# A change to a kernel

A Trainium2 kernel in raw Bass. Each change is traced through the code before it is run; then its result is given, and at the end why.

## The inputs

From the reference program:

~~~python
D_MODEL = 1024
BATCH = 1
SEQ = 1024
DEPTH = 1
N_META = 16
NORM_EPS = 1e-6
RWKV_HEADS = 16
RWKV_HEAD_DIM = 64
RWKV_WIDTH = RWKV_HEADS * RWKV_HEAD_DIM
DECAY_LORA = 64
AAA_LORA = 64
GATE_LORA = 128
RWKV_GN_EPS = 64e-5
RWKV_COLS = 3 * RWKV_WIDTH + DECAY_LORA + AAA_LORA + GATE_LORA
DIFF_HEADS = 8
DIFF_HEAD_DIM = 64
DIFF_V_DIM = 2 * DIFF_HEAD_DIM
DIFF_QK_WIDTH = DIFF_HEADS * 2 * DIFF_HEAD_DIM
DIFF_V_WIDTH = DIFF_HEADS * DIFF_V_DIM
DIFF_COLS = 2 * DIFF_QK_WIDTH + DIFF_V_WIDTH
ROPE_THETA = 500000.0
ROPE_DIM = DIFF_HEAD_DIM // 4
Q_BLOCK = 128
GATE_COLS = 2 * D_MODEL
IN_COLS = RWKV_COLS + DIFF_COLS + GATE_COLS
N_GROUPS = 4
EXPERTS_PER_GROUP = 8
N_EXPERTS = N_GROUPS * EXPERTS_PER_GROUP
TOP_K = 2
EXPERT_FF = 512
MOE_BLOCK = 128
kernel_name = 'hybrid_rwkv7_diffattn_hmoe'
~~~

The reference program's inputs, by name, type and shape:

~~~text
x: float32 [1, 1024, 1024]
meta_tokens: float32 [16, 1024]
norm1_w: float32 [1, 1024]
w_in: float32 [1, 1024, 8448]
rwkv_mu: float32 [1, 3328]
rwkv_w0: float32 [1, 1024]
rwkv_w2: float32 [1, 64, 1024]
rwkv_a0: float32 [1, 1024]
rwkv_a2: float32 [1, 64, 1024]
rwkv_g2: float32 [1, 128, 1024]
rwkv_k_k: float32 [1, 1024]
rwkv_k_a: float32 [1, 1024]
rwkv_r_k: float32 [1, 16, 64]
rwkv_ln_w: float32 [1, 1024]
rwkv_ln_b: float32 [1, 1024]
q_norm_w: float32 [1, 64]
k_norm_w: float32 [1, 64]
lambda_q1: float32 [1, 64]
lambda_k1: float32 [1, 64]
lambda_q2: float32 [1, 64]
lambda_k2: float32 [1, 64]
diff_subln_w: float32 [1, 128]
w_branch_rwkv: float32 [1, 1024, 1024]
w_branch_diff: float32 [1, 1024, 1024]
w_out: float32 [1, 1024, 1024]
norm2_w: float32 [1, 1024]
router_group_w: float32 [1, 1024, 4]
router_group_b: float32 [1, 4]
router_expert_w: float32 [1, 1024, 32]
router_expert_b: float32 [1, 32]
expert_w_gate: float32 [1, 32, 1024, 512]
expert_w_up: float32 [1, 32, 1024, 512]
expert_w_down: float32 [1, 32, 512, 1024]
~~~

## The kernel

This version passes the check below. Parts that the changes do not touch are left out, as marked.

~~~python
import math
from contextlib import ExitStack
import numpy as np
import concourse.bass as bass
from concourse import mybir
F32 = mybir.dt.float32
F32R = mybir.dt.float32r
I32 = mybir.dt.int32
BF16 = mybir.dt.bfloat16
U32 = mybir.dt.uint32
ALU = mybir.AluOpType
ACT = mybir.ActivationFunctionType
AX = mybir.AxisListType
META, SEQ, D = 16, 1024, 1024
T = META + SEQ
TT = 104
NT = T // TT
TC = 52
# ... lines 19 to 21 left out
RH, RD = 16, 64
# ... lines 23 to 26 left out
DH, DD = 8, 64
# ... lines 28 to 30 left out
OPEN = 16
# ... lines 32 to 38 left out
    for _ in range(n):
        nc.tensor.matmul(out, c.ident[:], c.ident[:], start=True, stop=True)
class Chain:
    def __init__(self, eng, sem, start=0):
        self.eng, self.sem, self.n = eng, sem, start
# ... lines 44 to 47 left out
def scope(nc, st):
    def sb(name, shape, dt=F32):
        return st.enter_context(nc.sbuf_tensor(name, shape, dt))
    def ps(name, shape):
        return st.enter_context(nc.psum_tensor(name, shape, F32))
    sems = []
    def sem(name, first=OPEN):
        sems.append((nc.alloc_semaphore(name), first))
        return sems[-1][0]
    def begin():
        nc.all_engine_barrier()
        opening = [(x, first) for x, first in sems if first]
        for n, (x, first) in enumerate(opening):
            (nc.gpsimd, nc.tensor, nc.vector, nc.scalar)[n % 4].sem_inc(x, first)
        return st.enter_context(nc.Block())
    st.callback(lambda: nc.clear_and_free_semaphores([x for x, _ in sems]))
    return sb, ps, sem, begin
def constants(nc, c):
    with ExitStack() as st:
        sb, ps, sem, begin = scope(nc, st)
        zeroed = sem("ident_zeroed")
        block = begin()
        @block.gpsimd
        def _(pool):
            nc.gpsimd.memset(c.eps[:], EPS).then_inc(zeroed, 1)
            nc.gpsimd.memset(c.ident[:], 0.0).then_inc(zeroed, 1)
            pool.wait_ge(zeroed, 2 + OPEN)
            nc.gpsimd.affine_select(out=c.ident[:], in_=c.ident[:], compare_op=ALU.not_equal, fill=1.0,
                                    base=0, pattern=[[-1, 128]], channel_multiplier=1).then_inc(zeroed, 1)
            pool.wait_ge(zeroed, 3 + OPEN)
def norm1(nc, c):
    with ExitStack() as st:
        sb, ps, sem, begin = scope(nc, st)
# ... lines 81 to 90 left out
        u_done, t_done, high, low = sem("n1_u_done"), sem("n1_t_done"), sem("n1_high"), sem("n1_low")
        padded, early_in = sem("n1_padded"), sem("n1_early_in")
        block = begin()
        here = lambda t: slice(t * TT, (t + 1) * TT)
        @block.gpsimd
        def _(pool):
            for x in (c.uH, c.uL):
                nc.gpsimd.memset(x[:, :, T:TP].bitcast(F32), 0.0).then_inc(padded, 1)
            pool.wait_ge(padded, 2 + OPEN)
# ... lines 100 to 102 left out
        def _(sp):
            sp.dma_start(h[0:META, 0, :], c.meta_tokens).then_inc(h_in[0], 16)
            sp.dma_start(h[META:TT, 0, :], c.x[0, 0:TT - META, :]).then_inc(h_in[0], 16)
            sp.dma_start(w[:], c.norm1_w.to_broadcast([TT, D])).then_inc(w_in, 16)
            for t in range(1, NT):
                sp.dma_start(h[:, t, :], c.x[0, t * TT - META:(t + 1) * TT - META, :]).then_inc(h_in[t], 16)
            w_v = c.w_in.rearrange("o (p k) f -> p (o k) f", k=KD)
            for j in range(2):
                lora = 3 * D + 128 * j
                sp.dma_start(c.fw[:, j], w_v[:, :, lora:lora + 128]).then_inc(early_in, 16)
            sp.wait_ge(early_in, 32 + OPEN)
        @block.scalar
        def _(act):
            def spread(t):
                act.wait_ge(h_in[t], (32 if t == 0 else 16) + OPEN)
                nc.scalar.activation(sq[:], h[:, t, :], ACT.Square, accum_out=ms[:, t:t + 1]).then_inc(sq_done, 1)
                act.wait_ge(sq_done, t + 1 + OPEN)
                nc.scalar.activation(rs[:, t:t + 1], ms[:, t:t + 1], ACT.Sqrt, bias=c.eps[0:TT, :], scale=1.0 / D).then_inc(rs_done, 1)
            spread(0)
            spread(1)
            for t in range(NT):
                if t + 2 < NT:
                    spread(t + 2)
                act.wait_ge(t_done, t + 1 + OPEN)
                nc.scalar.copy(wide(c.uH, t), turned(t)).then_inc(high, 1)
        @block.vector
        def _(dve):
# ... lines 130 to 138 left out
            for t in range(NT):
# ... lines 140 to 142 left out
                nc.vector.tensor_tensor(wide(c.uL, t), turned(t), wide(c.uH, t), ALU.subtract).then_inc(low, 1)
            dve.wait_ge(low, NT + OPEN)
        @block.tensor
        def _(pe):
            for t in range(NT):
                pe.wait_ge(u_done, t + 1 + OPEN)
                if t >= 4:
                    pe.wait_ge(low, t - 3 + OPEN)
                for k in range(KD):
                    last = nc.tensor.transpose(pt[:, t % 4, k // 4, (k % 4) * TT:(k % 4 + 1) * TT],
                                               h[:, t, k::KD], c.ident[0:TT, 0:TT])
                last.then_inc(t_done, 1)
# ... lines 155 to 159 left out
def project_recurrent(nc, c):
    with ExitStack() as st:
        sb, ps, sem, begin = scope(nc, st)
# ... lines 163 to 166 left out
        wH = sb("pf_wH", [128, 2, KD, 128], F32R)
# ... lines 168 to 192 left out
        wa = sb("pf_wa", [128, 2, 128])
# ... lines 194 to 200 stand in the diff
        high = [sem(f"pf_high{s}") for s in range(2)]
        low = [sem(f"pf_low{s}") for s in range(2)]
# ... lines 203 to 209 stand in the diff
        KINDS = ("wa", "g", "ss", "bs")
# ... lines 211 to 215 left out
        block = begin()
        half = lambda h: slice(64 * h, 64 * h + 64)
# ... lines 218 to 230 left out
        def share(n):
# ... lines 232 to 235 left out
            return q(m, p), rest[:, m, p:p + 1]
# ... lines 237 to 243 stand in the diff
                tt(kh[:], kp[:], Pi[:], ALU.mult).then_inc(prep_pool, 1)
                pool.wait_ge(prep_dve, dv(p, "kk"))
                pool.wait_ge(wide_read["wa"], 6 * p + 6 + OPEN)
                if p > 0:
                    pool.wait_ge(stored[BHAT], 16 * p + OPEN)
                tt(b_[:], kk[:], a[:, p % 2, :], ALU.mult).then_inc(prep_pool, 1)
                pool.wait_ge(prep_pool, po(p, "b"))
                tt(b_[:], b_[:], Pi[:], ALU.mult).then_inc(prep_pool, 1)
        @block.sync
        def _(sp):
            row = lambda ap: ap.rearrange("o (f p) -> (o f) p", p=128)
            mu = c.rwkv_mu
            def load(n):
                s = n % 2
                if n >= 2:
                    sp.wait_ge(low[s], n // 2 + OPEN)
# ... lines 260 to 276 left out
            for j, src in enumerate((mu[:, 0:D], mu[:, D:2 * D], mu[:, 2 * D:3 * D], c.rwkv_w0, c.rwkv_a0,
                                     c.rwkv_k_k, c.rwkv_k_a, c.rwkv_r_k.rearrange("o h d -> o (h d)"))):
                sp.dma_start(rows_[NF * j:NF * j + NF, :], row(src)).then_inc(consts, 16)
# ... lines 280 to 283 left out
            sp.dma_start(rows_[NF * NP:NF * NP + 2, :], row(mu[:, 3 * D:RWKV_COLS])).then_inc(consts, 16)
# ... lines 285 to 294 stand in the diff
                for k, js in ((4, (KHAT,)), (5, (KAP, RHAT)), (6, (VAL, GATED, BHAT, BONUS))):
# ... lines 296 to 303 left out
                store(NF - 1, x)
# ... lines 305 to 311 stand in the diff
        @block.tensor
        def _(pe):
# ... lines 314 to 354 left out
            def multiply(n):
                s = n % 2
                p, slot = pair_of(n)
                pe.wait_ge(low[s], n // 2 + 1 + OPEN)
# ... lines 359 to 387 left out
        def _(act):
# ... lines 389 to 430 left out
            def gate(p):
# ... lines 432 to 468 left out
        def _(dve):
            tt, ts, stt = nc.vector.tensor_tensor, nc.vector.tensor_scalar, nc.vector.scalar_tensor_tensor
# ... lines 471 to 474 left out
            def mix(n):
                p, j = pair_of(n)
                dve.wait_ge(evicted, n + 1 + OPEN)
                dst = lo[:, j, :] if p < 0 else (mk, mr, v)[j][:]
                if p > 0 and j == 1:
                    dve.wait_ge(wide_done["bs"], 3 * p + OPEN)
                if p > 0 and j == 2:
                    dve.wait_ge(stored[VAL], 16 * p + OPEN)
                tt(dst, xs[:, n % 2, 0:T], xo[:, n % 2, 0:T], ALU.add).then_inc(mixed, 1)
# ... lines 484 to 573 left out
def project_heads(nc, c):
    NB = 2 * D // 512
    G = 512 // DD
    with ExitStack() as st:
        sb, ps, sem, begin = scope(nc, st)
        w = c.hw
        wH = sb("ph_wH", [128, 2, KD, 512], F32R)
# ... lines 581 to 599 left out
        low = sem("ph_low")
# ... lines 601 to 614 left out
        block = begin()
# ... lines 616 to 618 left out
        UNITS = [(blk, t) for blk in range(NB + 2) for t in range(TILES[blk])]
        QK = sum(TILES[:NB])
        rows = lambda t: TS if t < NS else META
# ... lines 622 to 625 left out
        def _(sp):
            for j, src in enumerate((c.q_norm_w, c.k_norm_w)):
                sp.dma_start(nw[:, j, :], src.to_broadcast([TS, DD])).then_inc(tables, 16)
            sp.dma_start(cos[:], c.rope_cos).then_inc(tables, 16)
            sp.dma_start(sin[:], c.rope_sin).then_inc(tables, 16)
            for j in range(2):
                sp.dma_start(c.gw[:, j], w_v[:, :, GATE_COL + 128 * j:GATE_COL + 128 * j + 128]).then_inc(early_in, 16)
            for blk in range(1, NB + 2):
                at = DIFF_COL + 512 * blk
                for k in range(KD):
                    sp.wait_ge(low, KD * (blk - 1) + k + 1 + OPEN)
                    sp.dma_start(w[:, k], w_v[:, k, at:at + 512]).then_inc(w_ready[k], 16)
            sp.wait_ge(early_in, 32 + OPEN)
        def multiply(pe, b, t, slot, blk=None):
# ... lines 640 to 677 left out
        def _(act):
            def stage(x):
                blk, t = UNITS[x]
# ... lines 681 to 748 left out
        def _(pool):
            pool.wait_ge(tables, 64 + OPEN)
            ch = Chain(pool, rope_step)
            for x, (blk, t) in enumerate(UNITS[:QK]):
                n = rows(t)
                pool.wait_ge(normed, x + 1 + OPEN)
                q3 = qn[0:n, x % 2, :].rearrange("p (g d) -> p g d", g=G)
                h = ROPE // 2
                cs = cos[0:n, t, :].unsqueeze(1).to_broadcast([n, G, ROPE])
                sn = sin[0:n, t, :].unsqueeze(1).to_broadcast([n, G, ROPE])
                ch(nc.gpsimd.tensor_tensor(ra[0:n], q3[:, :, 0:ROPE], cs, ALU.mult))
                ch(nc.gpsimd.tensor_tensor(rb[0:n, :, 0:h], q3[:, :, h:ROPE], sn[:, :, 0:h], ALU.mult))
                ch(nc.gpsimd.tensor_tensor(rb[0:n, :, h:ROPE], q3[:, :, 0:h], sn[:, :, h:ROPE], ALU.mult))
                nc.gpsimd.tensor_tensor(q3[:, :, 0:ROPE], ra[0:n], rb[0:n], ALU.add).then_inc(roped, 1)
                pool.wait_ge(roped, x + 1 + OPEN)
def attention(nc, c):
    with ExitStack() as st:
        sb, ps, sem, begin = scope(nc, st)
# ... lines 767 to 789 left out
        wH = sb("at_wH", [128, 2, KD, 128], F32R)
        wL = sb("at_wL", [128, 2, KD, 128], F32R)
        gev = sb("at_gev", [128, 2, 512])
        bank = ps("at_bank", [128, 8 * 512])
# ... lines 794 to 797 left out
        mask_made, cleared = sem("at_mask_made"), sem("at_cleared")
# ... lines 799 to 803 left out
        mixed = sem("at_mixed")
# ... lines 805 to 815 left out
        block = begin()
# ... lines 817 to 841 left out
        def _(sp):
# ... lines 843 to 846 left out
            def load(h):
# ... lines 848 to 852 left out
                rows = c.vD.rearrange("n p d -> (n p) d")[:, h * 128:(h + 1) * 128]
# ... lines 854 to 887 left out
        def _(pool):
            nc.gpsimd.memset(v[:, :, 0, :], 0.0).then_inc(cleared, 1)
            nc.gpsimd.memset(a[:, :, 0:LEAD], 0.0).then_inc(cleared, 1)
            nc.gpsimd.memset(maskf[:], 0.0).then_inc(mask_made, 1)
            pool.wait_ge(mask_made, 1 + OPEN)
            nc.gpsimd.affine_select(out=maskf[:], in_=maskf[:], compare_op=ALU.is_ge, fill=-3.0e38,
                                    base=0, pattern=[[-1, TS]], channel_multiplier=1).then_inc(mask_made, 1)
# ... lines 895 to 1006 left out
            def mix(u):
                s, m = u % 2, keys(u)
                dve.wait_ge(exped, 2 * u + 2 + OPEN)
                ch(nc.vector.reciprocal(rden[:, u % 4, :], den[:, u % 4, :]))
                ch(nc.vector.tensor_scalar(rel[:, s:s + 1], rden[:, u % 4, 1:2], den[:, u % 4, 0:1], nlam[:], ALU.mult, ALU.mult))
                if u >= 2:
                    dve.wait_ge(pv_done, u - 1 + OPEN)
                nc.vector.scalar_tensor_tensor(out=a[:, s, LEAD:LEAD + m], in0=e[:, s, 1, 0:m],
                                               scalar=rel[:, s:s + 1], in1=e[:, s, 0, 0:m],
                                               op0=ALU.mult, op1=ALU.add).then_inc(mixed, 1)
# ... lines 1017 to 1090 left out
PX = 64 + TC
# ... lines 1092 to 1099 left out
    rows = src.rearrange("o (d e h p) f -> e p (o d) h f", e=2, h=2, p=RD)
# ... lines 1101 to 1103 left out
def rwkv(nc, c):
    with ExitStack() as st:
        sb, ps, sem, begin = scope(nc, st)
# ... lines 1107 to 1131 left out
        G = sb("rw_G", [128, 2, 2, TC])
# ... lines 1133 to 1135 left out
        S = sb("rw_S", [128, 2, 2, RD])
        SP = sb("rw_SP", [128, 2, RD])
        bank = ps("rw_bank", [128, 8, 512])
# ... lines 1139 to 1145 left out
        block = begin()
        mm, tr = nc.tensor.matmul, nc.tensor.transpose
        half = lambda h: slice(64 * h, 64 * h + 64)
        here = lambda h: slice(64 * h, 64 * h + TC)
# ... lines 1150 to 1389 left out
        def _(act):
            def solve(ch, n):
# ... lines 1392 to 1394 left out
                two = bank[0:PX, bx, 0:2 * TC].rearrange("p (e t) -> p e t", e=2)
# ... lines 1396 to 1449 left out
            zero = lambda b, n: nc.scalar.mul(bank[:, b, 0:n], c.eps[:].to_broadcast([128, n]), 0.0)
# ... lines 1451 to 1494 left out
        def _(dve):
            tt, ts = nc.vector.tensor_tensor, nc.vector.tensor_scalar
# ... lines 1497 to 1567 left out
NE = NG * EG
FF = 512
SLOTS = 128
OVER = 2 * SEQ // (SLOTS + 1)
NBLK = NE + OVER
BIG = 1.0e30
TS = 128
NS = SEQ // TS
# ... lines 1576 to 1579 left out
def merge_branches(nc, c):
    with ExitStack() as st:
        sb, ps, sem, begin = scope(nc, st)
# ... lines 1583 to 1592 left out
        wH = sb("mb_wH", [128, 2, KD, 128], F32R)
# ... lines 1594 to 1596 left out
        bank = ps("mb_bank", [128, 8, 512])
# ... lines 1598 to 1605 left out
        w_high, w_low = sem("mb_w_high"), sem("mb_w_low")
        o_squared, ms_done, rs_done, ri_done = (sem("mb_" + n) for n in ("o_squared", "ms_done", "rs_done", "ri_done"))
        o_normed, o_turned, o_high, o_low = (sem("mb_o_" + n) for n in ("normed", "turned", "high", "low"))
        product, opened, gated, summed = sem("mb_product"), sem("mb_opened"), sem("mb_gated"), sem("mb_summed")
        block = begin()
# ... lines 1611 to 1665 left out
        def _(pool):
            pool.wait_ge(*normed("mean"))
            nc.gpsimd.tensor_tensor(Y, Y, over_heads(0), ALU.subtract).then_inc(n_pool, 1)
            pool.wait_ge(*normed("rin"))
            nc.gpsimd.tensor_tensor(Yq, Y, over_heads(3), ALU.mult).then_inc(n_pool, 1)
        @block.tensor
        def _(pe):
            def rows(q, k, parts=(0, 1)):
                aH, aL = (yH, yL) if q < KD else (oH, oL)
                for n in parts:
                    cols = slice(n * 512, (n + 1) * 512)
                    last = three(nc, bank[:, 2 * (q % 2) + n, :], wH[:, q % 2, k, :], wL[:, q % 2, k, :],
                                 aH[:, k, cols], aL[:, k, cols], k == 0, k == KD - 1)
                if k == KD - 1 and n == 1:
                    last.then_inc(product, 1)
# ... lines 1681 to 1812 left out
        def _(dve):
# ... lines 1814 to 1837 left out
            def gate(q):
# ... lines 1839 to 1910 left out
def output_and_route(nc, c):
    NR = NG + NE
    with ExitStack() as st:
        sb, ps, sem, begin = scope(nc, st)
# ... lines 1915 to 1926 left out
        bank = ps("or_bank", [128, 8, 512])
# ... lines 1928 to 1941 left out
        h_out = [sem(f"or_h_out{s}") for s in range(2)]
        u_out = [sem(f"or_u_out{s}") for s in range(2)]
        first_high, first_low = sem("or_first_high"), sem("or_first_low")
        block = begin()
        @block.sync
        def _(sp):
            for s in range(2):
                sp.dma_start(h[:, s, :], c.x[0, s * TS:(s + 1) * TS, :]).then_inc(h_in[s], 16)
            sp.dma_start(n2[:], c.norm2_w.to_broadcast([TS, D])).then_inc(w_in, 16)
            sp.dma_start(wr[:, :, 0:NG], c.router_group_w.rearrange("o (k p) e -> p (o k) e", p=128)).then_inc(w_in, 16)
            sp.dma_start(wr[:, :, NG:NR], c.router_expert_w.rearrange("o (k p) e -> p (o k) e", p=128)).then_inc(w_in, 16)
            sp.dma_start(c.bias[:, 0:NG], c.router_group_b.to_broadcast([TS, NG])).then_inc(early_in, 16)
            sp.dma_start(c.bias[:, NG:], c.router_expert_b.to_broadcast([TS, NE])).then_inc(early_in, 16)
            for t in range(NS):
                s, m = t % 2, t // 2
                if 2 <= t < 5:
                    sp.dma_start(c.wx[0][:, t - 2].rearrange("p (k f) -> p k f", k=KD if t < 4 else FF // 128),
                                 expert_weights(c, 0)[t - 2]).then_inc(early_in, 16)
                if t >= 2:
                    sp.wait_ge(normed, t - 1 + OPEN)
# ... lines 1962 to 1968 stand in the diff
                sp.wait_ge(h_out[s], 16 * NS // 2 + OPEN)
# ... lines 1970 to 1972 left out
        def _(pool):
            nc.gpsimd.iota(c.iota[:], pattern=[[1, SLOTS]], base=0, channel_multiplier=0,
# ... lines 1975 to 1981 stand in the diff
            pool.wait_ge(made, 5 + OPEN)
            nc.gpsimd.affine_select(out=c.lt[:], in_=c.lt[:], compare_op=ALU.is_gt, fill=0.0, base=0,
                                    pattern=[[1, TS]], channel_multiplier=-1).then_inc(made, 1)
            pool.wait_ge(made, 6 + OPEN)
# ... lines 1986 to 2031 left out
        def _(dve):
            def m_split(t):
                dve.wait_ge(m_high, t + OPEN)
                nc.vector.tensor_tensor(mL[:, t % 2], c.mT[:, :, t * TS:(t + 1) * TS], mH[:, t % 2], ALU.subtract).then_inc(m_low, 1)
            ch = Chain(dve, vec)
            for j in range(4):
                ks = slice(2 * j, 2 * j + 2)
                dve.wait_ge(first_high, j + 1 + OPEN)
                nc.vector.tensor_tensor(mL[:, 0, ks], c.mT[:, ks, 0:TS], mH[:, 0, ks], ALU.subtract).then_inc(first_low, 1)
# ... lines 2041 to 2058 left out
        def _(act):
            def m_split(t):
                if t >= 2:
                    act.wait_ge(product, t - 1 + OPEN)
                nc.scalar.copy(mH[:, t % 2], c.mT[:, :, t * TS:(t + 1) * TS]).then_inc(m_high, 1)
            def move(t):
                s = t % 2
                act.wait_ge(turned, t + 1 + OPEN)
                nc.scalar.copy(uT[:, s, :].rearrange("p (b n) -> p b n", b=2), bank[:, 4:6, :]).then_inc(moved, 1)
            def keep(t):
                act.wait_ge(logits, t + 1 + OPEN)
                nc.scalar.copy(c.logits[:, t, :], bank[:, 6, 0:NR]).then_inc(kept, 1)
            for j in range(4):
                ks = slice(2 * j, 2 * j + 2)
                nc.scalar.copy(mH[:, 0, ks], c.mT[:, ks, 0:TS]).then_inc(first_high, 1)
            m_split(1)
            for t in range(NS):
# ... lines 2076 to 2081 left out
                nc.scalar.activation(rs[:, s:s + 1], ms[:, s:s + 1], ACT.Sqrt, bias=c.eps[:],
                                     scale=1.0 / D).then_inc(rs_done, 1)
# ... lines 2084 to 2093 left out
def experts(nc, c):
    with ExitStack() as st:
# ... lines 2096 to 2101 stand in the diff
        xTL = sb("ex_xTL", [128, 2, KD, SLOTS], F32R)
        sg = sb("ex_sg", [SLOTS, FF])
        hid = sb("ex_hid", [SLOTS, FF])
# ... lines 2105 to 2107 left out
        wH = sb("ex_wH", [128, 2, KD * FF], F32R)
        wL = sb("ex_wL", [128, 2, KD * FF], F32R)
        bank = ps("ex_bank", [128, 8, 512])
# ... lines 2111 to 2125 stand in the diff
        GATE_BANK = (2, 7)
        EARLY = 6
        UP_BANK = 3
        G, U, DN = range(3)
        rank = lambda j, n: 3 * n + (-1, 1, 3)[j]
        ORANK = 3 * NE
        raw = lambda j, s: c.wx[s][:, j]
# ... lines 2133 to 2139 stand in the diff
            n, (flat, used) = math.prod(shape), rooms[t]
            rooms[t][1] += n
# ... lines 2142 to 2147 left out
        oh1, oh2 = scratch(Y, NS, NE), scratch(Y, NS, NE)
        sm = scratch(Y, 10, NS)
# ... lines 2150 to 2155 stand in the diff
        def _(sp):
            def reload(j, s, n, r):
                sp.wait_ge(w_low, 2 * r + 2 + OPEN)
# ... lines 2159 to 2169 left out
            reload(U, 0, n, rank(U, n))
            reload(G, 1, n + 1, rank(G, n + 1))
# ... lines 2172 to 2181 stand in the diff
            def overflow(n):
                if n == OVER:
                    return
                sp.reg_load(used, c.over[0:1, 1, n:n + 1])
                with sp.If_ne(used, 0):
                    sp.reg_load(expert, c.over[0:1, 0, n:n + 1])
                    sp.wait_ge(w_low, 2 * (ORANK + 3 * n) + OPEN)
# ... lines 2189 to 2193 left out
        @block.gpsimd
        def _(pool):
# ... lines 2196 to 2206 stand in the diff
                if n == OVER:
                    return
                pool.reg_load(used, c.over[0:1, 1, n:n + 1])
# ... lines 2210 to 2215 stand in the diff
            nc.tensor.matmul(out, aH, bH, start=first, stop=False)
            nc.tensor.matmul(out, aL, bH, start=False, stop=False)
            return nc.tensor.matmul(out, aH, bL, start=False, stop=last)
        def turn_x(pe, s, n, times):
            pe.wait_ge(gathered[s], 16 * times + 16)
# ... lines 2221 to 2223 left out
            last.then_inc(x_turned, 1)
        def into_hidden(pe, out, s, r, w, ks=range(KD)):
            for k in ks:
                if k % 4 == 0:
                    pe.wait_ge(w_low, 2 * r + k // 4 + 1 + OPEN)
                last = three(out, xTH[:, s, k, :], xTL[:, s, k, :], wH[:, w, k * FF:(k + 1) * FF],
                             wL[:, w, k * FF:(k + 1) * FF], k == 0, k == KD - 1)
                if k % 4 == 3:
                    last.then_inc(w_used, 1)
        def gate(pe, s, n, r, w, ks=range(KD)):
            if ks[0] == 0:
                pe.wait_ge(x_low, n + 1 + OPEN)
                pe.wait_ge(mixed, n - 1 + OPEN)
            into_hidden(pe, bank[:, GATE_BANK[s], :], s, r, w, ks)
        def up(pe, s, n, r, w):
            pe.wait_ge(mixed, n + OPEN)
            into_hidden(pe, bank[:, UP_BANK, :], s, r, w)
        def turn_h(pe, n):
            pe.wait_ge(mixed, n + 1 + OPEN)
            for k in range(FK):
                last = nc.tensor.transpose(bank[:, 4, k * 128:(k + 1) * 128], hid[:, k::FK], c.ident[:])
# ... lines 2245 to 2251 stand in the diff
                    for o in range(2):
                        cols = slice(k * D + o * 512, k * D + (o + 1) * 512)
                        last = three(bank[:, 5 + o, :], hTH[:, k, :], hTL[:, k, :], wH[:, w, cols], wL[:, w, cols],
                                     k == 0, k == FK - 1)
                last.then_inc(w_used, 1)
        def place(pe):
# ... lines 2258 to 2263 left out
            nc.tensor.matmul(PC, c.ones[:], pre[:, NS - 1, :], start=False, stop=True).then_inc(ranked, 1)
            keep_awake(nc, c, bank[:, UP_BANK, 0:128], 42)
            for n in range(2 * NS):
                if n % NS == 0:
# ... lines 2268 to 2273 stand in the diff
            keep_awake(nc, c, bank[:, UP_BANK, 0:128], 26)
            turn_x(pe, 0, 0, 0)
            keep_awake(nc, c, bank[:, UP_BANK, 0:128], 8)
# ... lines 2277 to 2282 stand in the diff
                    gate(pe, 1 - s, n + 1, rank(G, n + 1), s, range(EARLY))
                    turn_h(pe, n)
                    gate(pe, 1 - s, n + 1, rank(G, n + 1), s, range(EARLY, KD))
# ... lines 2286 to 2312 left out
        def _(act):
            def high(j, s, h, r, w, times, free):
                act.wait_ge(w_in[j][s], 16 * (times + s) + OPEN)
                act.wait_ge(w_used, free + OPEN)
                part = slice(h * HALF, (h + 1) * HALF)
                nc.scalar.copy(wH[:, w, part], raw(j, s)[:, part]).then_inc(w_high, 1)
            def split(j, s, h, r, w, times):
                high(j, s, h, r, w, times, 2 * (r - 2) + h + 1)
            def move_x(s, n):
                act.wait_ge(x_turned, n + 1 + OPEN)
                nc.scalar.copy(xTH[:, s].rearrange("p (b k) t -> p b (k t)", b=2), bank[:, 0:2, :]).then_inc(x_high, 1)
# ... lines 2324 to 2339 stand in the diff
            nc.scalar.activation(ge, ge, ACT.Exp).then_inc(g_exp, 1)
# ... lines 2341 to 2351 left out
            with act.Fori(0, NE // 2 - 1) as i:
                for s in range(2):
# ... lines 2354 to 2356 left out
                    split(U, 1 - s, 1, rank(U, n + 1), s, i + s)
                    open_gate(1 - s, n + 1, rank(G, n + 1))
# ... lines 2359 to 2365 stand in the diff
            split(U, 1, 0, rank(U, n + 1), 0, i)
# ... lines 2367 to 2377 stand in the diff
                if n == OVER:
                    return
                act.reg_load(used, c.over[0:1, 1, n:n + 1])
                with act.If_ne(used, 0):
# ... lines 2382 to 2385 left out
                    for h in range(2):
                        high(U, 0, h, r + 1, 1, n + NE // 2, 2 * r)
                    for h in range(2):
# ... lines 2389 to 2401 stand in the diff
                dve.wait_ge(w_high, 2 * r + h + 1 + OPEN)
                part = slice(h * HALF, (h + 1) * HALF)
                nc.vector.tensor_tensor(wL[:, w, part], raw(j, s)[:, part], wH[:, w, part], ALU.subtract).then_inc(w_low, 1)
            def low_x(s, n):
                dve.wait_ge(x_high, n + 1 + OPEN)
                flat = lambda t: t[:, s].rearrange("p (b k) t -> p b (k t)", b=2)
                nc.vector.tensor_tensor(flat(xTL), bank[:, 0:2, :], flat(xTH), ALU.subtract).then_inc(x_low, 1)
            def low_h(n):
                dve.wait_ge(h_high, n + 1 + OPEN)
# ... lines 2411 to 2422 stand in the diff
                over_g = lambda a: a.unsqueeze(2).to_broadcast([TS, NS, NG])
                over_e = lambda a: a.unsqueeze(2).to_broadcast([TS, NS, NE])
                iot = lambda n: c.iota[:, 0:n].unsqueeze(1).to_broadcast([TS, NS, n])
# ... lines 2426 to 2435 left out
                tt(ge, gl, over_g(r(M_)), ALU.subtract).then_inc(shifted, 1)
# ... lines 2437 to 2446 left out
                dve.sem_inc(o_ready, 1)
                tt(r(DF), r(M2), r(M1), ALU.subtract).then_inc(shifted, 1)
# ... lines 2449 to 2468 left out
                two = [TS, 2 * NS, NB2]
# ... lines 2470 to 2485 left out
                ch(ts(r(DEN), r(E2), 1.0, None, ALU.add))
                ch(tt(r(DEN), r(DEN), r(GSUM), ALU.mult))
# ... lines 2488 to 2495 stand in the diff
                ob = sg[:, 0:OVER * NE].rearrange("p (o e) -> p o e", o=OVER)
                of = hid[:, 0:2 * OVER].rearrange("p (a o) -> p a o", a=2)
# ... lines 2498 to 2502 left out
                ch(ts(of[:, 0, :], of[:, 0, :], float(NE - 1), None, ALU.min))
                nc.vector.tensor_copy(c.over[:], of[0:1, :, :]).then_inc(over_ready, 1)
                dve.wait_ge(over_ready, 1 + OPEN)
# ... lines 2506 to 2511 stand in the diff
            low_x(1, 1)
            for h in range(2):
                low(G, 1, h, rank(G, 1), 0)
# ... lines 2515 to 2541 stand in the diff
                    return
                dve.reg_load(used, c.over[0:1, 1, n:n + 1])
                with dve.If_ne(used, 0):
                    r = ORANK + 3 * n
                    low_x(0, n + NE)
                    for j in range(3):
                        for h in range(2):
# ... lines 2549 to 2587 stand in the diff
    c.meta_tokens = ins["meta_tokens"]
# ... lines 2589 to 2623 left out
    c.out = out
# ... lines 2625 to 2633 stand in the diff
    with ExitStack() as st:
        sb = lambda name, shape, dt=F32: st.enter_context(nc.sbuf_tensor(name, shape, dt))
        c.ident = sb("ident", [128, 128])
# ... lines 2637 to 2643 stand in the diff
        constants(nc, c)
        with ExitStack() as st2:
# ... lines 2646 to 2661 left out
        with ExitStack() as st2:
# ... lines 2663 to 2670 left out
            if upto >= 5:
# ... lines 2672 to 2678 left out
                if upto >= 6:
                    output_and_route(nc, c)
        with ExitStack() as st2:
# ... lines 2682 to 2689 stand in the diff
    ang = np.arange(T, dtype=np.float32)[:, None] * freq[None, :].astype(np.float32)
# ... lines 2691 to 2724 left out
~~~

## The check

Each version is built for the chip and then run in the instruction-level simulator with its race detector on. The run must end, and the outputs must be finite and agree with the reference within bounds. A version can fail by a data race, a semaphore race, a deadlock, NaN or inf, wrong values, a read of memory that it has not written, or a refusal by the build. The simulator fills memory that was never written with NaN and refuses most reads of bytes that still belong to an earlier tile.

## Change 1, to the kernel above

~~~diff
--- before.py
+++ after.py
@@ -194,7 +194,6 @@
         g2 = sb("pf_g2", [128, 2, 128])
         ones = sb("pf_ones", [128, 128])
         ones_row = sb("pf_ones_row", [128, TC])
-        zero = sb("pf_zero", [SLOTS, D])
         acc = ps("pf_acc", [128, 2, 3, 512])
         wide = ps("pf_wide", [128, 2, 512])
         w_ready = [sem(f"pf_w_ready{s}") for s in range(2)]
@@ -203,7 +202,7 @@
         product = [sem(f"pf_product{s}") for s in range(2)]
         evicted = sem("pf_evicted")
         mixed, gate_out = sem("pf_mixed"), sem("pf_gate_out")
-        zeroed, cleared, head_in = sem("pf_zeroed"), sem("pf_cleared"), sem("pf_head_in")
+        head_in = sem("pf_head_in")
         consts, par_turned, par_read, made = sem("pf_consts"), sem("pf_par_turned"), sem("pf_par_read"), sem("pf_made")
         lora = sem("pf_lora")
         wa_in, g2_in = [sem(f"pf_wa_in{z}") for z in range(2)], [sem(f"pf_g2_in{z}") for z in range(2)]
@@ -237,7 +236,6 @@
         @block.gpsimd
         def _(pool):
             tt = nc.gpsimd.tensor_tensor
-            nc.gpsimd.memset(zero[:], 0.0).then_inc(zeroed, 1)
             for p in range(NF):
                 pool.wait_ge(prep_act, ac(p, "Pi"))
                 pool.wait_ge(prep_dve, dv(p, "kp"))
@@ -285,10 +283,6 @@
             load_lora(0)
             load_lora(1)
             for n in range(2, NTILE + 1):
-                if n == 8:
-                    sp.wait_ge(zeroed, 1 + OPEN)
-                    for x in range(NE, NBLK):
-                        sp.dma_start(c.yD[x * SLOTS:(x + 1) * SLOTS, :], zero[:]).then_inc(cleared, 16)
                 load(n)
                 if n == NTILE:
                     sp.dma_start(c.hw[:], w_v[:, :, DIFF_COL:DIFF_COL + 512]).then_inc(head_in, 16)
@@ -305,7 +299,6 @@
             sp.wait_ge(evicted, LASTG + 1 + OPEN)
             sp.dma_start(c.pT[RT + GT - 1, :, META:], xs[:, LASTG % 2, 1 + META:1 + T]).then_inc(gate_out, 16)
             sp.wait_ge(gate_out, 16 + OPEN)
-            sp.wait_ge(cleared, 16 * OVER + OPEN)
             sp.wait_ge(head_in, 16 + OPEN)
             for j in range(7):
                 sp.wait_ge(stored[j], 16 * NF + OPEN)
@@ -1962,7 +1955,7 @@
                     sp.wait_ge(h_out[s], 16 * m + OPEN)
                     sp.dma_start(h[:, s, :], c.x[0, t * TS:(t + 1) * TS, :]).then_inc(h_in[s], 16)
                 sp.wait_ge(added, t + 1 + OPEN)
-                sp.dma_start(c.h2D[t], h[:, s, :]).then_inc(h_out[s], 16)
+                sp.dma_start(c.out[0, t * TS:(t + 1) * TS, :], h[:, s, :]).then_inc(h_out[s], 16)
                 sp.wait_ge(normed, t + 1 + OPEN)
                 sp.dma_start(c.u2D[t * TS:(t + 1) * TS, :], u[:, s, :]).then_inc(u_out[s], 16)
             for s in range(2):
@@ -1975,7 +1968,7 @@
                            allow_small_or_imprecise_dtypes=True).then_inc(made, 1)
             nc.gpsimd.iota(c.thr[:], pattern=[[0, NE], [SLOTS, 8]], base=SLOTS, channel_multiplier=0,
                            allow_small_or_imprecise_dtypes=True).then_inc(made, 1)
-            nc.gpsimd.iota(c.tid[:], pattern=[[TS, NS]], base=0, channel_multiplier=1,
+            nc.gpsimd.iota(c.tid[:], pattern=[[TS, NS]], base=SEQ, channel_multiplier=1,
                            allow_small_or_imprecise_dtypes=True).then_inc(made, 1)
             nc.gpsimd.memset(c.ones[:], 1.0).then_inc(made, 1)
             nc.gpsimd.memset(c.lt[:], 1.0).then_inc(made, 1)
@@ -2096,6 +2089,9 @@
         sb, ps, sem, begin = scope(nc, st)
         NB2 = NBLK + NBLK % 2
         idx = sb("ex_idx", [SLOTS, NB2], U32)
+        to = sb("ex_to", [SLOTS, NB2], U32)
+        pad = sb("ex_pad", [SLOTS, NB2])
+        share = sb("ex_share", [SLOTS, NB2])
         inc = sb("ex_inc", [128, NE])
         x = sb("ex_x", [SLOTS, 2, D])
         xTH = sb("ex_xTH", [128, 2, KD, SLOTS], F32R)
@@ -2111,15 +2107,15 @@
         gathered = [sem(f"ex_gathered{s}", 0) for s in range(2)]
         w_in = [[sem(f"ex_w{j}_in{s}") for s in range(2)] for j in "gud"]
         w_high, w_low, w_used = sem("ex_w_high"), sem("ex_w_low"), sem("ex_w_used")
-        over_stored, rows_in = sem("ex_over_stored"), sem("ex_rows_in")
+        rows_in, scattered = sem("ex_rows_in", 0), sem("ex_scattered", 0)
+        share_split, shared, share_ready, to_ready = (sem("ex_" + k) for k in ("share_split", "shared", "share_ready", "to_ready"))
         vec, shifted, g_exp, e2_exp = sem("ex_vec"), sem("ex_shifted"), sem("ex_g_exp"), sem("ex_e2_exp")
         o_ready, ranked, placed, found, idx_ready = (sem("ex_" + k) for k in ("o_ready", "ranked", "placed", "found", "idx_ready"))
         over_ready = sem("ex_over_ready")
         x_turned, x_high, x_low = sem("ex_x_turned"), sem("ex_x_high"), sem("ex_x_low")
-        opened, silu, mixed = sem("ex_opened"), sem("ex_silu"), sem("ex_mixed")
+        silu, mixed = sem("ex_silu"), sem("ex_mixed")
         h_turned, h_high, h_low = sem("ex_h_turned"), sem("ex_h_high"), sem("ex_h_low")
-        y_moved = sem("ex_y_moved")
-        y_out = [sem(f"ex_y_out{s}") for s in range(2)]
+        y_added = sem("ex_y_added")
         block = begin()
         FK = FF // 128
         HALF = KD * FF // 2
@@ -2133,7 +2129,7 @@
         def load(sp, j, s, e):
             sp.dma_start(raw(j, s).rearrange("p (k f) -> p k f", k=KD if j < 2 else FK),
                          expert_weights(c, e)[j]).then_inc(w_in[j][s], 16)
-        PR, PC, PI = bank[:, 4, 0:NS * NE], bank[:, 5, 0:NE], bank[:, 6, 0:NB2]
+        PR, PC, PI, PS = bank[:, 4, 0:NS * NE], bank[:, 5, 0:NE], bank[:, 6, 0:NB2], bank[:, 6, 64:64 + NB2]
         rooms = [[t[:].rearrange("p s d -> p (s d)"), 0] for t in (x, y)]
         X, Y = 0, 1
         def scratch(t, *shape):
@@ -2150,6 +2146,8 @@
         sf, blk = scratch(Y, 3, 2 * NS), scratch(Y, 2 * NS, NB2)
         here = wL[:, 1, 0:2 * NS * SLOTS].rearrange("p (n r) -> p n r", r=SLOTS)
         there = wL[:, 1, 2 * NS * SLOTS:2 * NS * (SLOTS + NB2)].rearrange("p (n b) -> p n b", b=NB2)
+        shH, shL = (wH[:, 1, h * 2 * NS * NB2:(h + 1) * 2 * NS * NB2].rearrange("p (n b) -> p n b", b=NB2) for h in range(2))
+        gH, gL = (wH[:, 1, 4 * NS * NB2 + h * 2 * NS:4 * NS * NB2 + (h + 1) * 2 * NS] for h in range(2))
         M_, GSUM, GI, M1, I1, M2, I2, DF, E2, DEN = range(10)
         WHOLE = 1.5 * 2.0 ** 23
         @block.sync
@@ -2172,10 +2170,6 @@
             reload(DN, 0, n, rank(DN, n))
             reload(U, 1, n + 1, rank(U, n + 1))
             reload(DN, 1, n + 1, rank(DN, n + 1))
-            sp.wait_ge(w_low, 2 * rank(U, NE - 1) + 2 + OPEN)
-            sp.dma_start(c.wx[1][:, 0:2].rearrange("p a w -> p (a w)").rearrange("p (n d) -> p n d", d=D),
-                         c.h2D.rearrange("n p d -> p n d")).then_inc(rows_in, 16)
-            sp.wait_ge(rows_in, 16 + OPEN)
             sp.wait_ge(over_ready, 1 + OPEN)
             expert = sp.alloc_register("ex_sp_expert")
             used = sp.alloc_register("ex_sp_used")
@@ -2196,11 +2190,29 @@
             def gather(n):
                 s = n % 2 if n < NE else 0
                 pool.indirect_dma_start(x[:, s, :], None, c.u2D, bass.IndirectOffsetOnAxis(ap=idx[:, n:n + 1], axis=0)).then_inc(gathered[s], 16)
+            def rows(n):
+                pool.indirect_dma_start(y[:, n % 2, :], None, c.out[0], bass.IndirectOffsetOnAxis(ap=idx[:, n:n + 1], axis=0)).then_inc(rows_in, 16)
+            def scatter(n):
+                pool.wait_ge(y_added, n + 1 + OPEN)
+                pool.indirect_dma_start(c.out[0], bass.IndirectOffsetOnAxis(ap=to[:, n:n + 1], axis=0), y[:, n % 2, :], None,
+                                        bounds_check=SEQ - 1, oob_is_err=False).then_inc(scattered, 16)
+                pool.wait_ge(scattered, 16 * n + 16)
             pool.wait_ge(idx_ready, 1 + OPEN)
+            gather(0)
+            gather(1)
+            pool.wait_ge(share_split, 1 + OPEN)
+            pool.wait_ge(to_ready, 1 + OPEN)
+            rows(0)
+            for n in range(2, 4):
+                pool.wait_ge(x_turned, n - 1 + OPEN)
+                gather(n)
             for n in range(NE):
-                if n >= 2:
-                    pool.wait_ge(x_turned, n - 1 + OPEN)
-                gather(n)
+                if n + 4 < NE:
+                    pool.wait_ge(x_turned, n + 3 + OPEN)
+                    gather(n + 4)
+                scatter(n)
+                if n + 1 < NE:
+                    rows(n + 1)
             pool.wait_ge(over_ready, 1 + OPEN)
             used = pool.alloc_register("ex_pool_used")
             def overflow(n):
@@ -2210,6 +2222,8 @@
                 with pool.If_ne(used, 0):
                     pool.wait_ge(x_turned, n + NE + OPEN)
                     gather(n + NE)
+                    rows(n + NE)
+                    scatter(n + NE)
                     overflow(n + 1)
             overflow(0)
         def three(out, aH, aL, bH, bL, first, last):
@@ -2245,7 +2259,7 @@
             last.then_inc(h_turned, 1)
         def project(pe, n, r, w):
             pe.wait_ge(h_low, n + 1 + OPEN)
-            pe.wait_ge(y_moved, n + OPEN)
+            pe.wait_ge(y_added, n + OPEN)
             for h in range(2):
                 pe.wait_ge(w_low, 2 * r + h + 1 + OPEN)
                 for k in range(2 * h, 2 * h + 2):
@@ -2268,6 +2282,11 @@
                     pe.wait_ge(placed, n // NS + 1 + OPEN)
                 last = nc.tensor.matmul(PI, here[:, n, :], there[:, n, :], start=(n == 0), stop=(n == 2 * NS - 1))
             last.then_inc(found, 1)
+            pe.wait_ge(share_split, 1 + OPEN)
+            for n in range(2 * NS):
+                nc.tensor.matmul(PS, here[:, n, :], shH[:, n, :], start=(n == 0), stop=False)
+                last = nc.tensor.matmul(PS, here[:, n, :], shL[:, n, :], start=False, stop=(n == 2 * NS - 1))
+            last.then_inc(shared, 1)
         @block.tensor
         def _(pe):
             place(pe)
@@ -2277,6 +2296,7 @@
             gate(pe, 0, 0, 0, 0)
             turn_x(pe, 1, 1, 0)
             up(pe, 0, 0, rank(U, 0), 1)
+            pe.wait_ge(share_ready, 1 + OPEN)
             with pe.Fori(0, NE // 2 - 1) as i:
                 for s in range(2):
                     n = 2 * i + s
@@ -2324,16 +2344,10 @@
             def open_gate(s, n, r):
                 act.wait_ge(w_used, 2 * r + 2 + OPEN)
                 act.wait_ge(mixed, n + OPEN)
-                nc.scalar.activation(sg[:], bank[:, GATE_BANK[s], :], ACT.Sigmoid).then_inc(opened, 1)
+                nc.scalar.activation(sg[:], bank[:, GATE_BANK[s], :], ACT.Silu).then_inc(silu, 1)
             def move_h(n):
                 act.wait_ge(h_turned, n + 1 + OPEN)
                 nc.scalar.copy(hTH[:].rearrange("p k t -> p (k t)"), bank[:, 4, :]).then_inc(h_high, 1)
-            def move_y(s, n, times, r):
-                act.wait_ge(w_used, 2 * r + 2 + OPEN)
-                act.wait_ge(y_out[s], 16 * times + OPEN)
-                nc.scalar.copy(y[:, s, :].rearrange("p (o f) -> p o f", o=2), bank[:, 5:7, :]).then_inc(y_moved, 1)
-                act.wait_ge(y_moved, n + 1 + OPEN)
-                act.dma_start(c.yD[bass.ds(n * SLOTS, SLOTS), :], y[:, s, :]).then_inc(y_out[s], 16)
             for h in range(2):
                 split(G, 0, h, 0, 0, 0)
             act.wait_ge(shifted, 1 + OPEN)
@@ -2359,7 +2373,6 @@
                     move_x(s, n + 2)
                     for h in range(2):
                         split(G, s, h, rank(G, n + 2), 1 - s, i + 1)
-                    move_y(s, n, i, rank(DN, n))
                     for h in range(2):
                         split(DN, 1 - s, h, rank(DN, n + 1), s, i + s)
             n, i = NE - 2, NE // 2 - 1
@@ -2367,11 +2380,9 @@
             move_h(n)
             split(U, 1, 1, rank(U, n + 1), 0, i)
             open_gate(1, n + 1, rank(G, n + 1))
-            move_y(0, n, i, rank(DN, n))
             for h in range(2):
                 split(DN, 1, h, ORANK - 1, 1, i)
             move_h(n + 1)
-            move_y(1, n + 1, i, ORANK - 1)
             act.wait_ge(over_ready, 1 + OPEN)
             used = act.alloc_register("ex_act_used")
             def overflow(n):
@@ -2389,13 +2400,8 @@
                         high(DN, 0, h, r + 2, 0, n + NE // 2, 2 * r + 2)
                     open_gate(0, n + NE, r)
                     move_h(n + NE)
-                    move_y(0, n + NE, n + NE // 2, r + 2)
-                    act.wait_ge(y_out[0], 16 * (n + NE // 2 + 1) + OPEN)
-                    act.sem_inc(over_stored, 1)
                     overflow(n + 1)
             overflow(0)
-            for s in range(2):
-                act.wait_ge(y_out[s], 16 * NE // 2 + OPEN)
         @block.vector
         def _(dve):
             def low(j, s, h, r, w):
@@ -2411,12 +2417,16 @@
                 flat = lambda t: t[:].rearrange("p k t -> p (k t)")
                 nc.vector.tensor_tensor(flat(hTL), bank[:, 4, :], flat(hTH), ALU.subtract).then_inc(h_low, 1)
             def mix(s, n, r):
-                dve.wait_ge(opened, n + 1 + OPEN)
+                dve.wait_ge(silu, n + 1 + OPEN)
                 dve.wait_ge(h_turned, n + OPEN)
-                nc.vector.tensor_tensor(hid[:], bank[:, GATE_BANK[s], :], sg[:], ALU.mult).then_inc(silu, 1)
-                dve.wait_ge(silu, n + 1 + OPEN)
                 dve.wait_ge(w_used, 2 * r + 2 + OPEN)
-                nc.vector.tensor_tensor(hid[:], bank[:, UP_BANK, :], hid[:], ALU.mult).then_inc(mixed, 1)
+                nc.vector.tensor_tensor(hid[:], bank[:, UP_BANK, :], sg[:], ALU.mult).then_inc(mixed, 1)
+            def add_y(n, r):
+                dve.wait_ge(w_used, 2 * r + 2 + OPEN)
+                dve.wait_ge(rows_in, 16 * n + 16)
+                row = y[:, n % 2, :].rearrange("p (o f) -> p o f", o=2)
+                nc.vector.scalar_tensor_tensor(out=row, in0=bank[:, 5:7, :], scalar=share[:, n:n + 1], in1=row,
+                                               op0=ALU.mult, op1=ALU.add).then_inc(y_added, 1)
             def route():
                 tt, ts, red = nc.vector.tensor_tensor, nc.vector.tensor_scalar, nc.vector.tensor_reduce
                 ch = Chain(dve, vec)
@@ -2488,8 +2498,17 @@
                 ch(nc.vector.reciprocal(c.gate[:, 0, :], r(DEN)))
                 ch(tt(c.gate[:, 1, :], c.gate[:, 0, :], r(E2), ALU.mult))
                 dve.wait_ge(found, 1 + OPEN)
-                nc.vector.tensor_copy(idx[:], PI).then_inc(idx_ready, 1)
-                ch(nc.vector.tensor_copy(c.sidx[:].rearrange("p j t -> p (j t)"), sf[:, 0, :]))
+                ts(idx[:], PI, float(SEQ), -float(SEQ), ALU.max, ALU.add).then_inc(idx_ready, 1)
+                gates = c.gate[:].rearrange("p j t -> p (j t)")
+                per = lambda a: a.unsqueeze(2).to_broadcast(two)
+                ch(nc.vector.tensor_copy(gH, gates))
+                ch(tt(gL, gates, gH, ALU.subtract))
+                ch(tt(shH, blk, per(gH), ALU.mult))
+                ch(tt(shL, blk, per(gL), ALU.mult))
+                dve.sem_inc(share_split, 1)
+                ch(ts(pad[:], PI, 1.0, 4.0 * SEQ, ALU.is_lt, ALU.mult))
+                nc.vector.scalar_tensor_tensor(out=to[:], in0=PI, scalar=-float(SEQ), in1=pad[:],
+                                               op0=ALU.add, op1=ALU.add).then_inc(to_ready, 1)
                 return ch
             def spill(ch):
                 ts, tt = nc.vector.tensor_scalar, nc.vector.tensor_tensor
@@ -2506,6 +2525,8 @@
             ch = route()
             for h in range(2):
                 low(G, 0, h, 0, 0)
+            dve.wait_ge(shared, 1 + OPEN)
+            nc.vector.tensor_copy(share[:], PS).then_inc(share_ready, 1)
             low_x(0, 0)
             for h in range(2):
                 low(U, 0, h, rank(U, 0), 1)
@@ -2515,27 +2536,30 @@
             low(DN, 0, 0, rank(DN, 0), 1)
             mix(0, 0, rank(U, 0))
             low(DN, 0, 1, rank(DN, 0), 1)
-            with dve.Fori(0, NE // 2 - 1) as i:
-                for s in range(2):
-                    n = 2 * i + s
-                    low_h(n)
-                    for h in range(2):
-                        low(U, 1 - s, h, rank(U, n + 1), s)
-                    low_x(s, n + 2)
-                    for h in range(2):
-                        low(G, s, h, rank(G, n + 2), 1 - s)
-                    low(DN, 1 - s, 0, rank(DN, n + 1), s)
-                    mix(1 - s, n + 1, rank(U, n + 1))
-                    low(DN, 1 - s, 1, rank(DN, n + 1), s)
+            dve.wait_ge(share_ready, 1 + OPEN)
+            for n in range(NE - 2):
+                s = n % 2
+                low_h(n)
+                for h in range(2):
+                    low(U, 1 - s, h, rank(U, n + 1), s)
+                low_x(s, n + 2)
+                for h in range(2):
+                    low(G, s, h, rank(G, n + 2), 1 - s)
+                add_y(n, rank(DN, n))
+                low(DN, 1 - s, 0, rank(DN, n + 1), s)
+                mix(1 - s, n + 1, rank(U, n + 1))
+                low(DN, 1 - s, 1, rank(DN, n + 1), s)
             n = NE - 2
             low_h(n)
             for h in range(2):
                 low(U, 1, h, rank(U, n + 1), 0)
             low(DN, 1, 0, ORANK - 1, 1)
+            add_y(n, rank(DN, n))
             mix(1, n + 1, rank(U, n + 1))
             low(DN, 1, 1, ORANK - 1, 1)
             low_h(n + 1)
             spill(ch)
+            add_y(n + 1, ORANK - 1)
             used = dve.alloc_register("ex_dve_used")
             def overflow(n):
                 if n == OVER:
@@ -2549,39 +2573,9 @@
                             low(j, 0, h, r + j, j % 2)
                     mix(0, n + NE, r + 1)
                     low_h(n + NE)
+                    add_y(n + NE, r + 2)
                     overflow(n + 1)
             overflow(0)
-def combine(nc, c):
-    with ExitStack() as st:
-        sb, ps, sem, begin = scope(nc, st)
-        h = c.wx[1][:, 0:2].rearrange("p a w -> p (a w)").rearrange("p (n d) -> p n d", d=D)
-        y = sb("co_y", [TS, NS, 2, D])
-        y_in = [sem(f"co_y_in{t}", 0) for t in range(NS)]
-        half = sem("co_half")
-        summed = sem("co_summed")
-        out = sem("co_out")
-        block = begin()
-        @block.gpsimd
-        def _(pool):
-            for t in range(NS):
-                for j in range(2):
-                    pool.indirect_dma_start(y[:, t, j, :], None, c.yD,
-                                            bass.IndirectOffsetOnAxis(ap=c.sidx[:, j, t:t + 1], axis=0)).then_inc(y_in[t], 16)
-        @block.vector
-        def _(dve):
-            for t in range(NS):
-                dve.wait_ge(y_in[t], 32)
-                nc.vector.scalar_tensor_tensor(out=h[:, t, :], in0=y[:, t, 0, :], scalar=c.gate[:, 0, t:t + 1], in1=h[:, t, :],
-                                               op0=ALU.mult, op1=ALU.add).then_inc(half, 1)
-                dve.wait_ge(half, t + 1 + OPEN)
-                nc.vector.scalar_tensor_tensor(out=h[:, t, :], in0=y[:, t, 1, :], scalar=c.gate[:, 1, t:t + 1], in1=h[:, t, :],
-                                               op0=ALU.mult, op1=ALU.add).then_inc(summed, 1)
-        @block.sync
-        def _(sp):
-            for t in range(NS):
-                sp.wait_ge(summed, t + 1 + OPEN)
-                sp.dma_start(c.out[0, t * TS:(t + 1) * TS, :], h[:, t, :]).then_inc(out, 16)
-            sp.wait_ge(out, 16 * NS + OPEN)
 def build(nc, ins, out, cst, upto=99, skip_at=False):
     c = Shared()
     c.x = ins["x"]
@@ -2625,9 +2619,7 @@
     dram = lambda name, shape, dt=F32: nc.dram_tensor(name, shape, dt, kind="Internal").ap()
     c.qkT = dram("s_qkT", [2 * DH, 128, T])
     c.vD = dram("s_v", [NT, TT, D])
-    c.h2D = dram("s_h2", [NS, TS, D])
     c.u2D = dram("s_u2", [SEQ, D])
-    c.yD = dram("s_y", [NBLK * SLOTS, D])
     c.oD = dram("s_o", [NS, TS, D])
     c.pT = dram("s_pT", [RT + GT, 128, T])
     c.rwD = dram("s_rw", [NF, 7, 128, T])
@@ -2637,7 +2629,6 @@
         c.eps = sb("eps", [128, 1])
         c.logits = sb("logits", [TS, NS, NG + NE])
         c.gate = sb("gate", [TS, 2, NS])
-        c.sidx = sb("sidx", [TS, 2, NS], U32)
         c.over = sb("over", [1, 2, OVER], I32)
         c.Pend = sb("Pend", [128, NF, NCH])
         c.ln = sb("ln", [128, 2, NF])
@@ -2682,8 +2673,6 @@
             c.wx.append(st2.enter_context(nc.sbuf_tensor("wx1", [128, 3, KD * FF], F32)))
             if upto >= 8:
                 experts(nc, c)
-            if upto >= 9:
-                combine(nc, c)
 def rope_tables():
     half = ROPE // 2
     freq = np.exp(np.float32(-math.log(THETA)) * np.arange(half, dtype=np.float32) * np.float32(2.0) / np.float32(ROPE))
~~~

### Trace

1. Hunks in order.
- project_recurrent: drops `zero`, `zeroed`, `cleared`, the memset, the yD zero DMAs and the wait on `cleared`.
- output_and_route: h2 is stored to `c.out` instead of `h2D`; `tid` iota base becomes SEQ.
- experts, SBUF: adds `to`, `pad`, `share`, each [128, NB2].
- Semaphores: `rows_in`, `scattered` start at 0; adds `share_split`, `shared`, `share_ready`, `to_ready`, `y_added`; drops `opened`, `y_moved`, `y_out`, `over_stored`.
- `PS` in bank 6 columns 64 onward; `shH`, `shL`, `gH`, `gL` are views of `wH[:, 1]`.
- SP: drops the h2D load.
- Pool: `rows`, `scatter`, gathers run four ahead.
- PE: `project` waits `y_added`; PS matmuls; wait on `share_ready`.
- ACT: Silu replaces Sigmoid; `move_y` goes.
- DVE: one-step `mix`, `add_y`, new `idx`/`to`/share code, `share` copy, Fori unrolled.
- `combine`, `h2D`, `yD`, `sidx` removed.

2. Sizes. NE = 32, NS = 8, OVER = 2048 // 129 = 15, NBLK = 47, NB2 = 48. PS is columns 64 to 111 of bank 6, PI 0 to 47. shH covers 0 to 767 of `wH[:, 1]`, shL 768 to 1535, gH 1536 to 1551, gL 1552 to 1567, all inside 4096. SBUF grows by 576 bytes a partition; no sum can be formed.

3. Removed blocks. `zeroed` and `cleared` lose increments and waits together. `opened` and `y_moved` lose both in the printed hunks. `silu` now gets one increment per expert from ACT, and `mix` waits n + 1 + OPEN; the counts agree.

4. Bank 6 between PE and DVE. The PS matmuls write bank 6 on all 128 partitions (`here[:, n, :]` has 128 columns). Their only new guard is `pe.wait_ge(share_split, 1 + OPEN)`. Does every DVE read of PI in that bank finish before them? DVE order in `route`:
- `ts(idx[:], PI, ...)` reads bank 6, increments `idx_ready`;
- four `ch(...)` ops;
- `dve.sem_inc(share_split, 1)`;
- `ch(ts(pad[:], PI, ...))` reads bank 6;
- `scalar_tensor_tensor(out=to[:], in0=PI, ...)` reads bank 6, increments `to_ready`.
The last two reads are issued after the increment that releases PE. PE waits on neither `to_ready` nor `vec` before the 32 PS matmuls, and DVE does not wait on `shared` until after `low(G, 0, h, 0, 0)`. The Trainium skill, "PSUM — Partial Sum Buffer", states that two engines on one bank and quadrant collide even at disjoint columns, and that the guard must be by bank and quadrant, not by address. Both sides start straight off the same increment: PE writes columns 64 to 111 while DVE reads columns 0 to 47 of the same bank, all four quadrants. Nothing orders them on any schedule.

5. PI's data under `start=(n == 0)`. The same page says the first matmul clears bits over the bank but not data, so PI's values stay; later PS matmuls accumulate only on columns 64 to 111. Values are not harmed by this, only the collision of step 4 remains.

6. The increment itself. `dve.sem_inc(share_split, 1)` is a sequencer increment, which alone would not signal completion. It follows `ch(tt(shL, ...))`; the body of `Chain.__call__` is left out, and its use for read-after-write chains such as `ch(reciprocal)` then `ch(tensor_scalar)` implies a wait after each op. The finding of step 4 holds either way.

7. `wH[:, 1]` as scratch. ACT writes `wH[:, 1, part]` in `high` for U of expert 0 (w = 1, r = rank(U, 0) = 1). `split` gives free = 2(1 − 2) + h + 1 = −1 or 0, so the `w_used` wait passes at once. The line calling that split is left out, so what precedes it is unseen. If it follows `move_x(0, 0)`, the wait on `x_turned` puts it after `turn_x`, which PE issues after the PS matmuls; matmuls complete in program order, and that closes it. Otherwise it would be a further race. `wL[:, 1]` is rewritten by `low(U, 0, h, ...)` after `dve.wait_ge(shared, 1 + OPEN)`, which is ordered.

8. The read of PS. `tensor_copy(share[:], PS)` waits `shared`. The next PE writes to bank 6 are `project(0)`, after `pe.wait_ge(share_ready, 1 + OPEN)`. `keep_awake` uses bank 3, `turn_x` banks 0 and 1, `gate` bank 2 or 7. No conflict here. `add_y` reads `share` after `dve.wait_ge(share_ready, ...)`.

9. `y` as scratch and as row buffer. `blk`, `sf`, `sm`, `oh1` live in `y`. `rows(0)` writes `y[:, 0]` after `share_split` and `to_ready`, so after `tt(shL, blk, ...)`. `spill` prints only `sg`, `hid`, `c.over`; its other lines are left out.

10. Gathers. gather(2) waits `x_turned` ≥ 1 (turn 0 done, slot 0 free); gather(3) waits 2. Loop n = 0: waits 3, gather(4) into slot 0 after turn 2. n = 27: waits 30, gather(31) into slot 1 after turn 29. Slots are safe. Is there a cycle? scatter(0) sits behind the wait for turn_x(2); DVE runs `low_x(s, n + 2)` before `add_y(n)` anyway. turn_x(n + 3) needs gather(n + 3), issued in trip n − 1, before scatter(n − 1). `project(n + 1)` needs `y_added` n + 1, which needs rows(n), issued after scatter(n − 1). Every dependence points backwards.

11. rows and scatter. scatter(n) waits `y_added` n + 1, then `scattered` 16n + 16 before rows(n + 1) reads `c.out`. add_y(n) waits `rows_in` 16n + 16 with one rows DMA in flight at a time. Last trip: n = 31 gives `scattered` 512; overflow block 32 waits 528 on both. `w_used` ≥ 2r + 2, with r = rank(DN, n) up to n = 30 and ORANK - 1 for n = 31, marks `project(n)` complete before bank 5:7 is read. These counts match.

12. Indices. A filled slot has PI = SEQ + token, an empty one 0. `idx` = max(PI, 1024) − 1024 is token or 0. `pad` is 4096 for empty slots, so `to` = 3072, beyond `bounds_check=SEQ - 1` and dropped with `oob_is_err=False`. Filled slots in a block name distinct tokens. `idx` and `to` are U32 outputs from fp32 arithmetic, exact below 2^24.

13. Operands. Each new DVE op has one PSUM tensor input; GpSimd touches none. The share matmul pairs F32R views with 48 columns, as PI does. `sg`: ACT's `open_gate` waits `mixed` n before rewriting, and PE's `gate` waits `mixed` n − 1, which follows `silu` n − 1, before reusing a gate bank.

14. Weighing. Counts, indices and slot reuse close; no deadlock shows. The bank 6 conflict of step 4 is unordered on every schedule and comes early in `experts`; the possible `wH[:, 1]` race of step 7 is of the same class. The expected first failure is a PSUM bank conflict between the PS matmuls and the DVE reads of PI for `pad` and `to`.

Verdict before the run: it fails with a data race (chance of passing: 17 in 100).

### Result

The version failed with a data race.

~~~text
PsumBankConflict: PSUM bank conflict (core 0): DVE READ(ex_bank) and the earlier PE WRITE(ex_bank) both use PSUM bank 6, partitions 0-31, and nothing orders them: the earlier instruction is PE instruction #15573 and engine DVE is only synchronized with PE instructions through #15555.
Prior Instruction I-29850 :  PE Matmult out=[dt.float32@ex_bank_set+3136:[[4096, 128], [1, 48]]] in=[dt.float32r@ex_wH_set+5248:[[8192, 128], [1, 48]], dt.float32r@ex_wL_set+5120:[[8192, 128], [1, 128]]] start_tensor_calc=False stop_tensor_calc=False tile_size=(128, 128) tile_position=(0, 0) 
Current Instruction I-32694 : DVE TensorScalarPtr out=[dt.float32@ex_pad_set:[[48, 128], [1, 48]]] in=[dt.float32@ex_bank_set+3072:[[4096, 128], [1, 48]], 1, 4096] op0=AluOpType.is_lt reverse0=False op1=AluOpType.mult reverse1=False apply_transpose=False is_tensor_scalar_addr=False is_scalar_tensor_tensor=False is_tensor_tensor_scan=False negate_second_output=False  update:S[ex_vec]++1
~~~

## Trying a fix

Step 4 found it. The current DVE instruction I-32694 is the `pad` read of PI; the earlier PE matmul I-29850 writes PS at +3136, both in bank 6. PE #15573 waits only for `share_split`. It must also wait for `to_ready`, which follows the last PI read.

~~~diff
--- before.py
+++ after.py
@@ -2284,4 +2284,5 @@
             last.then_inc(found, 1)
             pe.wait_ge(share_split, 1 + OPEN)
+            pe.wait_ge(to_ready, 1 + OPEN)
             for n in range(2 * NS):
                 nc.tensor.matmul(PS, here[:, n, :], shH[:, n, :], start=(n == 0), stop=False)
~~~

`to_ready` comes from the last PI read, after the chained `pad` op, so all PS matmuls follow every DVE read of bank 6. Its count is 1 + OPEN, and DVE waits for `shared` only later, so no cycle forms. The wait uses no space. What remains is what the early stop hid: ACT writing `wH[:, 1]` from an unseen place, `Silu` values, and the row gathers and scatters. Chance of passing: 72 in 100.

The patched version passed the check.

The pass confirms that the added wait orders bank 6 and that no second fault showed in the simulator; the patched version was not run on a chip. It cures the fault and gives up the overlap of the `PS` matmuls with the `pad` and `to` reads. "Every DVE read of bank 6" is false: the `share` copy reads it after `shared`.

## Why change 1 failed

The rule is in the Trainium skill, "PSUM — Partial Sum Buffer": two engines must be ordered per bank and quadrant, even at disjoint columns. Before the change TensorE's next write to bank 6 was `project(0)`, behind `h_low`, which DVE raises after its one read of `PI`. A chip would be harmed where the accesses overlap: a collision error and mostly wrong reads, here of scatter indices (not run).

The trace in hindsight. Step 4 decided it: it listed the DVE order, placed the `pad` and `to` reads of `PI` after the increment of `share_split`, and applied the bank rule to disjoint columns. Two details are off: step 13 gives each new DVE op one PSUM tensor input, but the ops that write `gH`, `gL`, `shH` and `shL` have none, and the 576 bytes of step 2 leave out the 64 bytes a partition freed with `sidx`.

Step 6 rested on the left-out body of `Chain`; steps 7, 8 and 9 rested on left-out ACT, PE and `spill` lines. The possible second race on `wH[:, 1]` in step 7 concerns ACT lines that the patched version keeps unchanged, and the detector found no race there. That pass also supports the counts of steps 10 to 12, in the simulator only.

To carry over. When a change places a new matmul output in free columns of a PSUM bank that is already in use, list every read and write of that bank by VectorE or ScalarE that is not known to finish before the increment that releases TensorE. Each that shares a quadrant with the output must be ordered against the matmuls, or the output needs another bank or other quadrants.
